# A change to a kernel

A Trainium2 kernel in Tile. Each change is traced through the code before it is run; then its result is given, and at the end why.

## The inputs

From the reference program:

~~~python
D_MODEL = 1024
BATCH = 1
SEQ = 256
DEPTH = 1
RET_HEADS = 4
RET_DK = 256
RET_DV = 512
RET_CHUNK = 128
RET_QK_W = RET_HEADS * RET_DK
RET_V_W = RET_HEADS * RET_DV
ATT_GROUPS = ((128, 1), (512, 4), (2048, 16))
N_ATT_GROUPS = len(ATT_GROUPS)
ATT_HEADS_PER_GROUP = 4
ATT_HEAD_DIM = 128
ATT_GROUP_W = ATT_HEADS_PER_GROUP * ATT_HEAD_DIM
N_ATT_HEADS = N_ATT_GROUPS * ATT_HEADS_PER_GROUP
REL_BUCKETS = 32
REL_MAX_DIST = 2048
D_FF = 4 * D_MODEL
N_BRANCHES = 2
RMS_EPS = 1e-6
GN_EPS = 1e-5
ROPE_BASE = 10000.0
IN_SIZES = ([RET_QK_W, RET_QK_W, RET_V_W, RET_V_W]
            + [ATT_GROUP_W] * (3 * N_ATT_GROUPS)
            + [D_MODEL] * N_BRANCHES)
IN_COLS = sum(IN_SIZES)
IN_OFFSETS = [sum(IN_SIZES[:i + 1]) for i in range(len(IN_SIZES) - 1)]
DEPTH_2 = 2
MLA_HEADS = 8
MLA_NOPE = 64
MLA_ROPE = 32
MLA_V = 64
MLA_Q_RANK = 256
MLA_KV_RANK = 128
Q_BLOCK = 128
POS_MAX_OFFSET = 4096
MLSTM_HEADS = 4
MLSTM_DH = 64
MLSTM_CHUNK = 64
M_INIT = -1e30
TOP_K = 2
def setup_inputs(seed=0):
    out = dict(first_inputs(seed))
    for name, value in second_inputs(seed + 1).items():
        if name != "x":
            out[name + "_2"] = value
    return out
def setup_inputs(seed=0):
    import zlib
    import numpy as np
    out = dict(_drawn_inputs(seed))
    spreads = {}
    factors = {'norm1_g': 3.435,
     'ret_gn_g': 5.767,
     'ret_gn_b': 5.675,
     'norm2_g': 2.747,
     'mla_q_norm_2': 8.0,
     'mla_kv_norm_2': 8.0,
     'mlstm_norm_2': 8.0,
     'ssd_conv_b_2': 8.0,
     'ssd_d_2': 8.0,
     'ssd_norm_2': 6.902,
     'router_group_b_2': 8.0,
     'router_expert_b_2': 7.161}
    for name, (base, spread) in spreads.items():
        noise = np.random.default_rng([zlib.crc32(name.encode()), seed]).standard_normal(out[name].shape)
        drawn = base * np.exp(spread * noise) if base else spread * noise
        out[name] = __import__('jax').numpy.asarray(drawn.astype(out[name].dtype))
    for name, factor in factors.items():
        out[name] = (out[name] * factor).astype(out[name].dtype)
    return out
~~~

## The kernel

This version passes the check below. Parts that the changes do not touch are left out, as marked.

~~~python
import itertools
import math
from contextlib import ExitStack, nullcontext
import numpy as np
import concourse.bass as bass
import concourse.tile as tile
from concourse import mybir
F32 = mybir.dt.float32
F32R = mybir.dt.float32r
I32 = mybir.dt.int32
AF = mybir.ActivationFunctionType
OP = mybir.AluOpType
# ... lines 13 to 15 left out
D = 1024
T = 256
KB = D // 128
RET_H, RET_DK, RET_DV = 4, 256, 512
# ... lines 20 to 23 left out
def host_constants():
# ... lines 25 to 27 left out
    half = RET_DK // 2
# ... lines 29 to 66 left out
class Kern:
    BANKS = {"mm": "X", "acc": "X", "A": "A", "y": "A", "B": "B", "gu": "B"}
    def __init__(self, tc, ctx, I, out):
        self.tc, self.nc, self.I, self.out = tc, tc.nc, I, out
        self.ctx = ctx
        self.cp = ctx.enter_context(tc.tile_pool(name="cp", bufs=1))
        self.ring = ctx.enter_context(tc.tile_pool(name="ring", bufs=3))
        self.xp = ctx.enter_context(tc.tile_pool(name="xp", bufs=2))
# ... lines 75 to 78 left out
        self.gate = self.mark = None
# ... lines 80 to 87 left out
    def ps(self, *shape, tag="sm"):
        tag = next(self.turns) if tag == "sm" else self.BANKS[tag]
        return self.pp.tile(list(shape), F32, name=self.nm("ps"), tag=tag, bufs=4 if tag == "X" else 2)
    def nm(self, s):
        self.n += 1
        return f"{s}_{self.n}"
    def small(self, *shape, tag="s", bufs=None, dt=F32):
        bufs = bufs or (16 if tag in ("s1", "s2", "s4") else 8)
        return self.sm.tile(list(shape), dt, name=self.nm(tag), tag=tag, bufs=bufs)
# ... lines 97 to 117 left out
    def wchunks(self, w, k0, k1, cols, free=None, **own):
        n = sum(c[1] for c in cols)
        step = CH // n
        for kb in range(k0, k1, step):
# ... lines 122 to 136 left out
    def proj_nat(self, xT, w, cols, k0=0, k1=KB, tag="mm", apart=False, free=None):
        n = sum(c[1] for c in cols)
        acc = [self.ps(128, 512, tag=tag) for _ in range(2)]
# ... lines 140 to 153 left out
    def proj_tr(self, xT, w, cols, k0=0, k1=KB, xk0=None, tag="mm", **own):
# ... lines 155 to 157 left out
        acc = [self.ps(128, 2, 256, tag=tag) for _ in range((nb + 1) // 2)]
        for kb, h, l in self.wchunks(w, k0, k1, cols, **own):
# ... lines 160 to 165 left out
    def proj_wide(self, xT, w, kbs, acc, xk0=0, first=True, last=True, hold=0, after=None):
# ... lines 167 to 170 left out
        for i, kb in enumerate(kbs):
# ... lines 172 to 196 left out
        self.nc.gpsimd.tensor_scalar(t, src, scale, eps, op0=OP.mult, op1=OP.add)
        self.nc.gpsimd.tensor_tensor(dst, t, self.mhalf[:, :w] if len(src.shape) == 2 else
                                     self.mhalf[:, :w].rearrange("p (a b) -> p a b", a=src.shape[1]), op=OP.pow)
    def split_to(self, hi, lo, src):
        return self.nc.scalar.activation(hi, src, AF.Copy), self.nc.vector.tensor_sub(lo, src, hi)
# ... lines 202 to 210 left out
    def new_T(self, name):
        return [self.xp.tile([128, KB, 256], F32R, name=self.nm(name), tag="xt", bufs=2) for _ in range(2)]
    def new_x(self, name):
        return self.xp.tile([128, 2, D], F32, name=self.nm(name), tag="xn", bufs=2)
# ... lines 215 to 218 left out
    def setup(self):
# ... lines 220 to 226 left out
        self.p2 = self.cp.tile([128, 118], F32, name="p2")
# ... lines 228 to 248 left out
    def first(self, done):
        nc, I, tc = self.nc, self.I, self.tc
        V, S, G, PE, SY = nc.vector, nc.scalar, nc.gpsimd, nc.tensor, nc.sync
# ... lines 252 to 262 left out
        S.activation(th, c_t, AF.Tanh, scale=0.5)
        V.tensor_scalar(th, th, 1.0, 0.5, op0=OP.add, op1=OP.mult)
        V.tensor_mul(sc, th, c_t)
        rp = ExitStack()
        pa = rp.enter_context(tc.tile_pool(name="pa", bufs=1))
        retT = pa.tile([128, KB, 256], F32, name="retT")
        pr_ = ExitStack()
        pr = pr_.enter_context(tc.tile_pool(name="pr", bufs=2))
# ... lines 271 to 329 left out
        ssq, rstd = self.small(128, 2, tag="s2"), self.small(128, 2, tag="s2")
        for t in range(2):
            stats(x, t, xn, ssq, rstd)
            S.activation(xn[:, t], x[:, t], AF.Copy, scale=rstd[:, t : t + 1])
            for b in range(0, KB, 4):
# ... lines 335 to 339 left out
                else:
                    S.activation(xT[:, b : b + 4, t * 128 : t * 128 + 128], p, AF.Copy)
# ... lines 342 to 345 left out
        a_q = [self.ps(128, 2, 256, tag="mm") for _ in range(2)]
        a_k = [self.ps(128, 2, 256, tag="mm") for _ in range(2)]
        a_v = [self.ps(128, 512) for _ in range(2)]
        ada_cols(0, 0, 1, False)
        for kb in range(KB):
            if kb + 1 < KB:
                ada_cols(0, kb + 1, 1, False)
            tmp = pr.tile([128, 256], F32, name=self.nm("ht"), tag="ht")
            S.activation(tmp, xT[:, kb, :], AF.Identity, scale=mod[:, 8 + kb : 9 + kb], bias=mod[:, kb : kb + 1])
            self.split_to(hT[0][:, kb, :], hT[1][:, kb, :], tmp)
# ... lines 356 to 359 left out
            for j, acc in enumerate((a_q, a_k)):
                for b in range(4):
                    bs = slice(b * 128, b * 128 + 128)
                    self.mm3(acc[b // 2][:, b % 2, :], (hi[:, j, bs], lo[:, j, bs]), xr, kb == 0 and b % 2 == 0, kb == KB - 1 and b % 2 == 1)
            for t in range(2):
                ts = slice(t * 128, t * 128 + 128)
                self.mm3(a_v[t], (hT[0][:, kb, ts], hT[1][:, kb, ts]), (hv[:, 0], lv[:, 0]), kb == 0, kb == KB - 1)
# ... lines 367 to 381 left out
        def vcopy(acc, pool, tag):
            v = pool.tile([128, 2, 512], F32, name=self.nm(tag), tag=tag)
            S.activation(v[:, 0], acc[0], AF.Copy)
            S.activation(v[:, 1], acc[1], AF.Copy)
            return v
        def ret_out(rT, k0):
            for c in range(2):
                acc = self.proj_tr(rT, I["w_ret_out"], [(c * 512, 512)], k0, k0 + 8, xk0=0)
                for j in range(2):
                    dst = retT[:, c * 4 + 2 * j : c * 4 + 2 * j + 2]
                    if k0 == 0:
                        S.activation(dst, acc[j], AF.Copy)
# ... lines 394 to 396 left out
        for h in range(RET_H):
# ... lines 398 to 419 left out
            for j in range(2):
                S.activation(sg[:, 2 * j : 2 * j + 2], a_g[j], AF.Tanh, scale=0.5)
# ... lines 422 to 425 left out
            if h % 2 == 0:
                rT = [pr.tile([128, KB, 256], F32R, name=self.nm("rT"), tag="rT") for _ in range(2)]
            o = [self.ps(128, 512) for _ in range(2)]
# ... lines 429 to 432 left out
            rs = self.small(128, 2, tag="s2")
# ... lines 434 to 437 left out
            self.rsqrt(rs, mv[:, :, 1], 1.0, 1e-5)
            y = pr.tile([128, 2, 512], F32, name=self.nm("y"), tag="y", bufs=1)
            for t in range(2):
                V.tensor_scalar(y[:, t], o[t], mv[:, t, 0:1], rs[:, t : t + 1], op0=OP.subtract, op1=OP.mult)
            r = pr.tile([128, 4, 256], F32, name=self.nm("r"), tag="r", bufs=1)
            for j in range(2):
# ... lines 444 to 448 left out
                for b in range(2):
                    ch = h * 4 + 2 * j + b
                    S.activation(r[:, 2 * j + b], p[:, b], AF.Identity, bias=p1[:, 64 + ch : 65 + ch], scale=p1[:, 48 + ch : 49 + ch])
            V.tensor_mul(r, r, sg)
            o4 = (h % 2) * 4
            self.split_to(rT[0][:, o4 : o4 + 4], rT[1][:, o4 : o4 + 4], r)
            if h % 2 == 1:
                late = (rT, (h - 1) * 4)
            if h == 0:
# ... lines 458 to 469 left out
                self.load_cols(self.p2, I["p2"], 118)
# ... lines 471 to 478 left out
        for g in range(ATT_G):
# ... lines 480 to 485 left out
            for j in range(2):
                S.activation(qT[:, 2 * j : 2 * j + 2].rearrange("p b (t i) -> p (b t) i", i=128), backwards(a[j].rearrange("p b (t i) -> p (b t) i", i=128)),
                             AF.Copy, scale=ATT_D ** -0.5)
            a = self.proj_tr(hT, w_in, [(base + 512, 512)])
            kT = pt.tile([128, 4, 256], F32, name=self.nm("kT"), tag="kT")
            for j in range(2):
                S.activation(kT[:, 2 * j : 2 * j + 2], a[j], AF.Copy)
# ... lines 493 to 497 left out
            for h in range(4):
# ... lines 499 to 505 left out
                S.activation(s[:, 0:256], s[:, 0:256], AF.Exp, bias=nmx[:, h, 1:2], accum_out=den[:, h, 1:2])
                S.activation(s[:, 256:384], s[:, 256:384], AF.Exp, bias=nmx[:, h, 0:1], accum_out=den[:, h, 0:1])
# ... lines 508 to 511 left out
                S.activation(e, p[:, :384], AF.Copy)
                p = self.ps(128, 2, 256)
                hs = slice(h * 128, h * 128 + 128)
# ... lines 515 to 518 left out
            o_all.append(o)
            mx_all.append(mx)
            den_all.append(den)
            for _ in range(2 if g else 1):
# ... lines 523 to 526 left out
        tb = pt.tile([128, KB, 256], F32, name="tb", bufs=1)
        for gate in range(2):
            for c in range(2):
                a = self.proj_tr(hT, w_in, [(6144 + 4608 + gate * D + c * 512, 512)])
                for j in range(2):
                    bs = slice(c * 4 + 2 * j, c * 4 + 2 * j + 2)
                    if gate == 0:
                        t = pt.tile([128, 2, 256], F32, name=self.nm("ta"), tag="s")
                        S.activation(t, a[j], AF.Tanh, scale=0.5)
                        V.scalar_tensor_tensor(retT[:, bs], t, 1.0, retT[:, bs], op0=OP.add, op1=OP.mult)
                    else:
                        S.activation(tb[:, bs], a[j], AF.Tanh, scale=0.5)
# ... lines 539 to 541 left out
        W = [self.small(128, 4, 2, tag="s8") for _ in range(3)]
# ... lines 543 to 554 left out
        for g in range(3):
            V.tensor_mul(W[g], W[g], tot)
            for t in range(2):
                for h in range(4):
                    hs = slice(h * 128, h * 128 + 128)
                    if g == 0:
                        S.activation(att[:, t, hs], o_all[0][:, t, hs], AF.Copy, scale=W[g][:, h, t : t + 1])
# ... lines 562 to 564 left out
        for j in range(2):
# ... lines 566 to 569 left out
            self.split_to(attT[0][:, 2 * j : 2 * j + 2], attT[1][:, 2 * j : 2 * j + 2], p)
        mT = self.new_T("mT")
        for c in range(2):
            a = self.proj_tr(attT, I["w_att_out"], [(c * 512, 512)], 0, 4)
            for j in range(2):
                bs = slice(c * 4 + 2 * j, c * 4 + 2 * j + 2)
                V.scalar_tensor_tensor(tb[:, bs], tb[:, bs], 1.0, a[j], op0=OP.add, op1=OP.mult)
                V.tensor_add(retT[:, bs], retT[:, bs], tb[:, bs])
                S.activation(retT[:, bs], retT[:, bs], AF.Copy, scale=0.5)
                self.split_to(mT[0][:, bs], mT[1][:, bs], retT[:, bs])
# ... lines 580 to 582 left out
        pm = pm_.enter_context(tc.tile_pool(name="pm", bufs=2))
# ... lines 584 to 589 left out
        acc = [[self.ps(128, 512, tag="mm") for _ in range(2)] for _ in range(2)]
        def residual(dst, src, acc, gate, t, ms):
            for c in range(2):
                cs = slice(c * 512, c * 512 + 512)
                tmp = pm.tile([128, 512], F32, name=self.nm("gx"), tag="gx")
                V.tensor_mul(tmp, acc[c][t], gate[:, cs])
                V.tensor_add(dst[:, t, cs], src[:, t, cs], tmp)
                S.activation(junk[:, t, cs], dst[:, t, cs], AF.Square, scale=D ** -0.5, accum_out=ms[:, c : c + 1])
        def rms(rstd, ms):
            t = self.small(128, 1, tag="s1")
            G.tensor_scalar(t, ms[:, 0:1], ms[:, 1:2], 1e-6, op0=OP.add, op1=OP.add)
            G.tensor_tensor(rstd, t, self.mhalf[:, 0:1], op=OP.pow)
        def second_norm(t):
            ms, rstd = self.small(128, 2, tag="s2"), self.small(128, 1, tag="s1")
            residual(x1, x, acc, g1, t, ms)
            rms(rstd, ms)
            ts = slice(t * 128, t * 128 + 128)
            for b in range(0, KB, 4):
                cs = slice(b * 128, b * 128 + 512)
                S.activation(junk[:, t, cs], x1[:, t, cs], AF.Copy, scale=rstd)
                p = self.ps(128, 4, 128)
                tmp = pm.tile([128, 4, 128], F32, name=self.nm("ht"), tag="ht")
# ... lines 612 to 614 left out
                for j in range(4):
                    kb = b + j
                    sh, A = mod[:, 16 + kb : 17 + kb], mod[:, 24 + kb : 25 + kb]
                    if j % 2:
                        V.tensor_scalar(tmp[:, j], p[:, j], A, sh, op0=OP.mult, op1=OP.add)
                    else:
                        S.activation(tmp[:, j], p[:, j], AF.Identity, bias=sh, scale=A)
                self.split_to(h2T[0][:, b : b + 4, ts], h2T[1][:, b : b + 4, ts], tmp)
        self.proj_wide(mT, I["w_o"], list(range(KB)), acc, hold=HI_BUFS - 1, after=second_norm)
        acc = [[self.ps(128, 512) for _ in range(2)] for _ in range(2)]
        nf = D_FF // 512
        def ff1(f):
            a = self.proj_tr(h2T, I["w_ff1"], [(f * 512, 512)], **(dict(pool=pm, wtag="f", bufs=4) if f == 0 else {}))
            hh = [pm.tile([128, 4, 256], F32R, name=self.nm("ffh"), tag=f"ffh{i}") for i in range(2)]
            for j in range(2):
# ... lines 630 to 632 left out
                self.split_to(hh[0][:, 2 * j : 2 * j + 2], hh[1][:, 2 * j : 2 * j + 2], r)
            return hh
        x2 = self.new_x("x2")
        def final(t):
            ms, rstd = self.small(128, 2, tag="s2"), self.small(128, 1, tag="s1")
            residual(x2, x1, acc, g2, t, ms)
            rms(rstd, ms)
            for c in range(2):
                cs = slice(c * 512, c * 512 + 512)
                V.scalar_tensor_tensor(x2[:, t, cs], x2[:, t, cs], rstd, gf[:, cs], op0=OP.mult, op1=OP.mult)
            done(t, x2)
        def ff2(f, hh):
            self.proj_wide(hh, I["w_ff2"], list(range(f * 4, f * 4 + 4)), acc, xk0=f * 4, first=f == 0, last=f == nf - 1,
# ... lines 646 to 654 left out
    def second_setup(self):
        nc, I = self.nc, self.I
        V, S, G, SY = nc.vector, nc.scalar, nc.gpsimd, nc.sync
# ... lines 658 to 664 left out
        self.wr = pc.tile([128, 2, KB, 20], F32, name="wr")
# ... lines 666 to 676 left out
        V.tensor_scalar(kk, kk, big, None, op0=OP.subtract)
# ... lines 678 to 691 left out
        p2 = self.p2
        for l in range(2):
            V.tensor_scalar(p2[:, l * 59 + 3 : l * 59 + 43], p2[:, l * 59 + 3 : l * 59 + 43], 0.5, None, op0=OP.mult)
        self.gw = pc.tile([128, 2, KB, 40], F32, name="gw")
        self.gs = pc.tile([128, 2, 40], F32, name="gs")
        for l in range(2):
            for i in range(2):
                c = l * 59 + 43 + 8 * i
                V.tensor_mul(self.gw[:, l, :, i * 20 : i * 20 + 20], self.wr[:, l], p2[:, c : c + 8].unsqueeze(2).to_broadcast([128, 8, 20]))
            p = self.ps(128, 40)
            for kb in range(KB):
                self.nc.tensor.matmul(p, self.ones, self.gw[:, l, kb], start=kb == 0, stop=kb == KB - 1)
            V.tensor_copy(self.gs[:, l], p)
            V.tensor_add(self.gs[:, l, 20:40], self.gs[:, l, 20:40], self.rows[:, l, 36:56])
        self.sel = pc.tile([48, 16], F32R, name="sel")
# ... lines 707 to 734 stand in the diff
        for cs in half:
            V.scalar_tensor_tensor(r[:, t, cs], r[:, t, cs], rs, b[:, cs], op0=OP.mult, op1=OP.add)
    def layer(self, l, x, xT, rounds, track, done):
        nc, I, tc = self.nc, self.I, self.tc
        V, S, G, PE, SY = nc.vector, nc.scalar, nc.gpsimd, nc.tensor, nc.sync
        w2 = I["w_in_2"][l]
        rows, p2 = self.rows[:, l], self.p2[:, l * 59 : l * 59 + 59]
        st_ = ExitStack()
        pa = st_.enter_context(tc.tile_pool(name=f"mix{self.nm('')}", bufs=2))
# ... lines 744 to 747 left out
        ssq = self.small(128, 2, 2, tag="s4")
        rst = self.small(128, 2, 2, tag="s4")
        G.memset(qn[:, :, 8, 0:64], 0.0)
        for t in range(2):
            S.activation(cn[:, t, 0:256], a[t][:, 0:256], AF.Square, accum_out=ssq[:, t, 0:1])
            S.activation(cn[:, t, 256:384], a[t][:, 256:384], AF.Square, accum_out=ssq[:, t, 1:2])
        V.tensor_scalar(ssq[:, :, 0], ssq[:, :, 0], 1.0 / 256, 1e-6, op0=OP.mult, op1=OP.add)
        V.tensor_scalar(ssq[:, :, 1], ssq[:, :, 1], 1.0 / 128, 1e-6, op0=OP.mult, op1=OP.add)
        G.tensor_tensor(rst, ssq, self.mhalf[:, :4].rearrange("p (a b) -> p a b", a=2), op=OP.pow)
        for t in range(2):
            V.tensor_scalar(cn[:, t, 0:256], a[t][:, 0:256], rst[:, t, 0:1], None, op0=OP.mult)
            V.tensor_scalar(cn[:, t, 256:384], a[t][:, 256:384], rst[:, t, 1:2], None, op0=OP.mult)
            S.activation(qn[:, t, 8, 64:96], a[t][:, 384:416], AF.Copy)
# ... lines 761 to 766 left out
        for t in range(2):
# ... lines 768 to 771 left out
            S.activation(sz[:, t], a[t][:, 16:272], AF.Tanh, scale=0.5)
            V.scalar_tensor_tensor(sz[:, t], sz[:, t], 1.0, a[t][:, 16:272], op0=OP.add, op1=OP.mult)
        cT = [pa.tile([128, 3, 256], F32R, name=self.nm("cT"), tag=f"cT{i}", bufs=1) for i in range(2)]
        for b in range(3):
# ... lines 776 to 778 left out
            tmp = pa.tile([128, 256], F32, name=self.nm("g"), tag="th")
            S.activation(tmp, p[:, 0], AF.Copy, scale=p2[:, b : b + 1])
            self.split_to(cT[0][:, b], cT[1][:, b], tmp)
# ... lines 782 to 785 left out
        S.activation(e, e, AF.Exp, scale=-1.0)
        V.tensor_scalar(z, e, 2.0, None, op0=OP.add)
# ... lines 788 to 793 left out
        V.scalar_tensor_tensor(e, e, 1.0, z, op0=OP.add, op1=OP.mult)
        V.tensor_scalar(e, e, 2.0, None, op0=OP.mult)
        sp = pa.tile([128, 2, 16], F32, name=self.nm("sp"), tag="sp", bufs=1)
        V.scalar_tensor_tensor(sp, v16, 0.0, e, op0=OP.max, op1=OP.add)
# ... lines 798 to 805 left out
        f, b_ = slice(0, 8), slice(8, 16)
# ... lines 807 to 831 left out
        S.activation(us, ur, AF.Copy)
# ... lines 833 to 843 left out
        def conv(j, acc):
# ... lines 845 to 847 left out
            S.activation(xp_[:, :, 2:258], acc, AF.Copy)
            for i, b in enumerate((2 * j, 2 * j + 1)):
                cw = lambda k: p2[:, 3 + k * 6 + b : 4 + k * 6 + b]
                S.activation(zc[:, b], xp_[:, i, 0:256], AF.Identity, scale=cw(0), bias=p2[:, 33 + b : 34 + b])
# ... lines 852 to 860 left out
        for t in range(2):
            ts = slice(t * 128, t * 128 + 128)
            for c in range(2):
                cs = slice(c * 384, c * 384 + 384)
# ... lines 865 to 867 left out
                S.activation(qn[:, t, c * 4 : c * 4 + 4], p[:, :384].rearrange("p (h c) -> p h c", c=96), AF.Copy)
# ... lines 869 to 871 left out
            tt = [self.small(128, 9, 16, tag="rp", bufs=4) for _ in range(4)]
# ... lines 873 to 888 left out
        for t in range(2):
            ts = slice(t * 128, t * 128 + 128)
            p = self.ps(128, 512, tag="A")
            self.mm3(p.rearrange("p (h c) -> p h c", c=64), (cT[0][:, 2, ts], cT[1][:, 2, ts]), (uh[:, :, 64:128], ul[:, :, 64:128]), True, True)
            S.activation(v[:, t], p, AF.Copy)
        qTs, kTs = [], []
        for hp in range(4):
# ... lines 896 to 900 left out
            S.activation(kT[:64], p[:64], AF.Copy)
            V.tensor_copy(kT[64:96], kr[64:96].unsqueeze(1).to_broadcast([32, 2, 256]))
            kTs.append(kT)
        den = pa.tile([128, 2, 8], F32, name=self.nm("den"), tag="den", bufs=1)
        def attend(hp):
# ... lines 906 to 910 left out
            S.activation(qT, p[:96], AF.Copy)
            kT = kTs[hp]
            PTs = []
            for j in range(2):
# ... lines 915 to 918 left out
                mx = self.small(128, 2, tag="s2")
                V.tensor_reduce(mx, p, axis=AX.X, op=OP.max)
                V.tensor_scalar(mx, mx, -(96.0 ** -0.5), None, op0=OP.mult)
                P = pa.tile([128, 2, 256], F32, name=self.nm("P"), tag="cv")
                for t in range(2):
                    S.activation(P[:, t], p[:, t], AF.Exp, bias=mx[:, t : t + 1], scale=96.0 ** -0.5, accum_out=den[:, t, h : h + 1])
                p = self.ps(128, 2, 256, tag="A")
                for s in range(2):
                    for t in range(2):
                        PE.transpose(p[:, s, t * 128 : t * 128 + 128], P[:, t, s * 128 : s * 128 + 128], self.ident)
                PT = pa.tile([128, 2, 256], F32, name=self.nm("PT"), tag="PT")
                S.activation(PT, p, AF.Copy)
                PTs.append(PT)
# ... lines 932 to 942 left out
        def decay(d, kind, h):
# ... lines 944 to 946 left out
            L = pa.tile([128, 384], F32, name=self.nm("L"), tag="L")
            full, half = (0, 1) if d == 0 else (1, 0)
            mb = self.mbF if d == 0 else self.mbB
            hs = slice(128, 256) if d == 0 else slice(0, 128)
            mh = mb[:, 0:128] if d == 0 else mb[:, 128:256]
            V.scalar_tensor_tensor(L[:, 0:256], q, UC[:, full, m : m + 1], mb, op0=OP.subtract, op1=OP.max)
            V.scalar_tensor_tensor(L[:, 256:384], q[:, hs], UC[:, half, m : m + 1], mh, op0=OP.subtract, op1=OP.max)
            S.activation(L, L, AF.Exp, scale=-1.0)
            return L, full, half, hs
        def spread(d, Gm, out, rhs, first, last):
            full, half = (0, 1) if d == 0 else (1, 0)
# ... lines 958 to 960 left out
            PE.matmul(out(t), Gm[:, 256:384], rhs(half), start=False, stop=last)
# ... lines 962 to 965 left out
        def space(h):
            g = h // 2
            if h == 0:
# ... lines 969 to 972 left out
                S.activation(xs, p, AF.Copy)
                for k in range(2):
# ... lines 975 to 978 left out
                    S.activation(cbs[k], p, AF.Copy)
            cb = cbs[g]
            Gs = []
            for d in range(2):
                L, full, half, hs = decay(d, 1, h)
# ... lines 984 to 986 left out
                V.scalar_tensor_tensor(Gm[:, 256:384], cb[:, half, hs], sp[:, half, m : m + 1], L[:, 256:384], op0=OP.mult, op1=OP.mult)
                Gs.append(Gm)
            p = self.ps(128, 2, 64, tag="B")
            hc = slice(h * 64, h * 64 + 64)
# ... lines 991 to 993 left out
        def space_end(g):
            gc = slice(g * 128, g * 128 + 128)
            ssq = self.small(128, 2, tag="s2")
            rst = self.small(128, 2, tag="s2")
            V.tensor_mul(yy[:, :, gc], yy[:, :, gc], sz[:, :, gc])
            for t in range(2):
                S.activation(sz[:, t, gc], yy[:, t, gc], AF.Square, accum_out=ssq[:, t : t + 1])
            self.rsqrt(rst, ssq, 1.0 / 512, 1e-6)
            for t in range(2):
                S.activation(H[:, t, 768 + g * 128 : 896 + g * 128], yy[:, t, gc], AF.Copy, scale=rst[:, t : t + 1])
        a_qk = [self.ps(128, 2, 256, tag="mm") for _ in range(2)]
        a_vo = [self.ps(128, 512, tag="mm") for _ in range(2)]
        qk_ = self.wchunks(w2, 0, KB, [(416, 512)])
        vo_ = self.wchunks(w2, 0, KB, [(928, 512)])
# ... lines 1008 to 1010 left out
        to = pa.tile([128, 2, 256], F32, name=self.nm("to"), tag="to", bufs=1)
        def bulk(i):
            for _ in range(2):
                if i < 4:
                    kb, hw, lw = next(qk_)
                    for b in range(4):
                        bs = slice(b * 128, b * 128 + 128)
                        self.mm3(a_qk[b // 2][:, b % 2, :], (hw[:, bs], lw[:, bs]), (xT[0][:, kb, :], xT[1][:, kb, :]),
                                 kb == 0 and b % 2 == 0, kb == KB - 1 and b % 2 == 1)
                else:
                    kb, hw, lw = next(vo_)
                    for t in range(2):
                        ts = slice(t * 128, t * 128 + 128)
                        self.mm3(a_vo[t], (xT[0][:, kb, ts], xT[1][:, kb, ts]), (hw, lw), kb == 0, kb == KB - 1)
            if i == 3:
                S.activation(mq[:, 0:2], a_qk[0], AF.Copy)
                S.activation(mq[:, 2:4], a_qk[1], AF.Copy, scale=0.125)
            if i == 7:
                for t in range(2):
                    S.activation(v65[:, t, :, 0:64], a_vo[t][:, 0:256].rearrange("p (h c) -> p h c", c=64), AF.Copy)
                    S.activation(to[:, t], a_vo[t][:, 256:512], AF.Tanh, scale=0.5)
        ND = pa.tile([128, 2, 2, 4, 65], F32, name=self.nm("ND"), tag="ND", bufs=1)
        def memory(h):
            hr = slice((h % 2) * 64, (h % 2) * 64 + 64)
# ... lines 1035 to 1038 left out
            S.activation(qk, p, AF.Copy)
            Gs = []
            for d in range(2):
                L, full, half, hs = decay(d, 0, h)
                Gm = pa.tile([128, 384], F32, name=self.nm("G"), tag="G", bufs=3)
                V.tensor_mul(Gm[:, 0:256], qk[:, full], L[:, 0:256])
                V.tensor_mul(Gm[:, 256:384], qk[:, half, hs], L[:, 256:384])
                Gs.append(Gm)
# ... lines 1047 to 1049 left out
            S.activation(ND[:, :, :, h], p, AF.Copy)
        hT = self.new_T("hT")
        r = self.new_x("r1")
        def heads_T(b):
# ... lines 1054 to 1057 left out
            if b >= 4:
                src = pa.tile([128, 256], F32, name=self.nm("tg"), tag="th")
                S.activation(src, p[:, 0], AF.Copy, scale=p2[:, 35 + b : 36 + b])
            self.split_to(hT[0][:, b], hT[1][:, b], src)
        def memory_end(hp):
# ... lines 1063 to 1076 left out
            rs = self.small(128, 2, 2, tag="s4")
# ... lines 1078 to 1081 left out
            S.activation(hh[:, :, 0], hs, AF.Square)
            V.tensor_reduce(va, hh[:, :, 0], axis=AX.X, op=OP.add)
            self.rsqrt(rs, va, 1.0 / 64, 1e-5)
            V.tensor_mul(hs, hs, wide(rs))
            hc = slice(hp * 128, hp * 128 + 128)
# ... lines 1087 to 1089 left out
        acc, wides = [], [int(u[1]) for u in ORDER if u[0] == "W"]
        def wide(b):
            if not acc:
                a = [self.ps(128, 512, tag="mm") for _ in range(4)]
                acc.extend([a[c], a[2 + c]] for c in range(2))
            self.proj_wide(hT, w_out, [b], acc, first=b == wides[0], last=False)
        units = {"A": attend, "B": bulk, "S": space, "M": memory, "E": memory_end, "F": space_end, "T": heads_T, "W": wide}
        for u in ORDER:
            units[u[0]](int(u[1]))
        lg = self.small(128, 2, 20, tag="lg", bufs=1)
        xh = self.new_T("xh")
        xh = [a.rearrange("p a b -> p (a b)").rearrange("p (t d) -> p t d", t=2) for a in xh]
        og = self.small(128, 2, 4, tag="og", bufs=1)
        gm = self.small(128, 2, tag="gm", bufs=1)
# ... lines 1104 to 1113 stand in the diff
            for j in range(4):
                PE.transpose(p[:, j], r[:, t, (4 * c + j) * 128 : (4 * c + j) * 128 + 128], self.ident)
            return lambda: S.activation(rTs[t][:, 4 * c : 4 * c + 4], p, AF.Copy)
        def logits(t):
            p = self.ps(128, 20, tag="B")
# ... lines 1119 to 1126 stand in the diff
            V.scalar_tensor_tensor(lg[:, t], self.gs[:, l, 0:20], nms[t][1][:, 0:1], p, op0=OP.mult, op1=OP.add)
            V.scalar_tensor_tensor(lg[:, t], lg[:, t], rs[t], self.gs[:, l, 20:40], op0=OP.mult, op1=OP.add)
            yield from self.first_max(lg[:, t, 0:4], gm[:, t : t + 1], og[:, t])
            p = self.ps(128, 4, tag="B")
            PE.matmul(p, self.stri, og[:, t], start=True, stop=t == 0)
            if t:
                PE.matmul(p, self.ones, og[:, 0], start=False, stop=True)
            out.append(p)
            V.tensor_tensor_reduce(self.small(128, 4, tag="s8"), self.gbase, og[:, t], 1.0, 0.0, OP.mult, OP.add, place[:, t, 1:2])
        def slots(t, p):
            V.tensor_tensor_reduce(self.small(128, 4, tag="s8"), p, og[:, t], 1.0, 0.0, OP.mult, OP.add, place[:, t, 0:1])
            yield
            yield from self.select(P, place, 0, t)
        def shares(t):
            one, four = lambda: self.small(128, 1, tag="s1"), lambda: self.small(128, 4, tag="s8")
            d, e = (self.small(128, 8, tag="s8") for _ in range(2))
            el4, el, rest, ce, o1, o2 = self.small(128, 4, 4, tag="s32"), four(), four(), four(), four(), four()
            m1, m2, gs, q = one(), one(), one(), one()
            V.tensor_mul(el4, lg[:, t, 4:20].rearrange("p (g e) -> p g e", g=4), og[:, t].unsqueeze(2).to_broadcast([128, 4, 4]))
# ... lines 1146 to 1163 left out
            V.scalar_tensor_tensor(q, m2, 1.0, gs, op0=OP.add, op1=OP.mult)
            yield
            V.scalar_tensor_tensor(ce, o2, m2, o1, op0=OP.mult, op1=OP.add)
            yield
            V.reciprocal(q, q)
            yield
            V.scalar_tensor_tensor(comb[:, t].rearrange("p (g e) -> p g e", g=4), og[:, t].unsqueeze(2).to_broadcast([128, 4, 4]), q,
# ... lines 1171 to 1177 stand in the diff
                next(g, None)
        def mixed(a, b, n=1):
            for _ in a:
                step(b, n)
        comb = self.small(128, 2, 16, tag="comb", bufs=1)
        run = self.held_wide(hT, w_out, LAST, acc)
        self.early = [self.wsplit(self.wraw(*self.gate_up_chunk(l, 0, 2 * j))) for j in range(EARLY)]
        with tc.manual_schedule():
            run(0, 0)
            run(0, 1)
            copy = rows(0, 0)
            run(1, 0)
            copy()
# ... lines 1191 to 1230 stand in the diff
    def first_max(self, src, mx, oh, find=True):
        V = self.nc.vector
        r1 = self.small(128, 1, tag="s1")
        if find:
            V.tensor_reduce(mx, src, axis=AX.X, op=OP.max)
            yield
        V.scalar_tensor_tensor(oh, src, mx, self.rank, op0=OP.is_equal, op1=OP.mult)
        yield
        V.tensor_reduce(r1, oh, axis=AX.X, op=OP.max)
        yield
        V.tensor_scalar(oh, oh, r1, None, op0=OP.is_equal)
        yield
    def select(self, P, place, rd, t):
        V = self.nc.vector
        slot = self.small(128, 1, tag="s1")
        V.tensor_scalar(slot, place[:, t, 0:1], 127.5, 1024.0, op0=OP.is_lt if rd else OP.is_gt, op1=OP.mult)
        yield
        V.scalar_tensor_tensor(slot, slot, place[:, t, 1:2], place[:, t, 0:1], op0=OP.add, op1=OP.add)
        yield
        if rd:
# ... lines 1251 to 1280 stand in the diff
            for t in range(2):
                PE.matmul(p, self.ones, og[:, t], start=t == 0, stop=t == 1)
            V.tensor_reduce(cnt, p, axis=AX.X, op=OP.max)
            V.tensor_max(self.count, self.count, cnt)
        out = self.new_x("mout")
        for rd in range(rounds):
            if rd:
# ... lines 1288 to 1306 stand in the diff
            def shares():
                p = self.ps(128, 4, 4, tag="gu")
                for g in range(4):
                    for t in range(2):
                        PE.matmul(p[:, g], Pf[:, t, g * 128 : g * 128 + 128], comb[:, t, g * 4 : g * 4 + 4],
                                  start=g == 0 and t == 0, stop=g == 3 and t == 1)
                V.tensor_copy(cs_, p[:, :, :])
            def gate_up(i, hh):
                hT = None
                g, e = divmod(i, 4)
                gs_ = slice(g * 128, g * 128 + 128)
                pg = self.ps(128, 512, tag="gu")
                for k0 in range(0, KB, 2):
                    hi, lo = load(*self.gate_up_chunk(l, i, k0))
                    for j in range(2):
                        kb = k0 + j
# ... lines 1323 to 1329 stand in the diff
                S.activation(th, pg[:, 0:256], AF.Silu)
                V.scalar_tensor_tensor(hh, pg[:, 256:512], cs_[:, g, e : e + 1], th, op0=OP.mult, op1=OP.mult)
                return hh, hT
            def turned(hh):
                p = self.ps(128, 2, 128, tag="gu")
                for j in range(2):
                    PE.transpose(p[:, j], hh[:, j * 128 : j * 128 + 128], self.ident)
                hT = [pa.tile([128, 2, 128], F32R, name=self.nm("ehT"), tag=f"ehT{i}") for i in range(2)]
                self.split_to(hT[0], hT[1], p)
                return hT
            def down(i, hT):
                g, e = divmod(i, 4)
                if e == 0:
                    ys[g] = [self.ps(128, 512, tag="y") for _ in range(2)]
                w = [load([(I["w_down"][l, i, j * 128 : j * 128 + 128].unsqueeze(1), 0)], 1, D) for j in range(2)]
                for c in range(2):
                    cs = slice(c * 512, c * 512 + 512)
                    for j in range(2):
                        self.mm3(ys[g][c], (hT[0][:, j], hT[1][:, j]), (w[j][0][:, 0, cs], w[j][1][:, 0, cs]), e == 0 and j == 0, e == 3 and j == 1)
                if e == 3:
                    yh = []
                    for c in range(2):
                        yh.append([pa.tile([128, 512], F32R, name=self.nm("yh"), tag=f"yh{k}") for k in range(2)])
                        self.split_to(yh[c][0], yh[c][1], ys[g][c])
                    ys[g] = yh
            def scatter(g, t):
                for c in range(2):
                    for k in range(2):
                        PE.matmul(acc[c][t], PT[:, g, t * 128 : t * 128 + 128], ys[g][c][k], start=g == 0 and k == 0, stop=g == 3 and k == 1)
# ... lines 1359 to 1364 stand in the diff
                        V.tensor_mul(x[:, t], x[:, t], g1)
                        V.tensor_add(x[:, t], x[:, t], b1)
                    ln2 = self.row(pa, I["ln2_g"][l], D, "lng"), self.row(pa, I["ln2_b"][l], D, "lnb")
                if i == 0:
                    for g in range(0, 4, 2):
                        p = self.ps(128, 2, 256, tag="y")
# ... lines 1371 to 1373 left out
                        S.activation(PT[:, g : g + 2], p, AF.Copy)
# ... lines 1375 to 1380 left out
            for t in range(2):
                scatter(3, t)
                if rd < rounds - 1:
                    for c in range(2):
                        cs = slice(c * 512, c * 512 + 512)
                        V.scalar_tensor_tensor(x[:, t, cs], acc[c][t], 1.0 / ALPHA, x[:, t, cs], op0=OP.mult, op1=OP.add)
                else:
                    self.normalize(out, t, x, [acc[c][t] for c in range(2)], ln2)
                    done(t, out)
        st_.close()
        return out
ALPHA = 4 ** 0.25
CH = 1024
RAW_BUFS = 6
HI_BUFS = 6
ADA_BUFS = 3
ADA_PE = 2
# ... lines 1398 to 1403 stand in the diff
    a = {k: np.asarray(v) for k, v in inp.items()}
    A = np.ascontiguousarray
    blk = lambda v: v.reshape(-1, 128)
    r = {}
    r["x"] = A(a["x"][0])
    r["c"] = A(a["c"][0])
# ... lines 1410 to 1421 left out
    r["p2"] = A(np.concatenate(rows))
# ... lines 1423 to 1432 left out
def build(tc, I, out, part=0):
    nc = tc.nc
    with ExitStack() as ctx:
# ... lines 1436 to 1458 left out
        if part == 2:
# ... lines 1460 to 1462 left out
            k.load_cols(k.p2, I["p2"], 118)
# ... lines 1464 to 1472 left out
        layers = lambda x, rounds, track: k.layer(1, k.layer(0, x, nxt["xT"], rounds, track, turn("y")), nxt["xT"], rounds, track, put(out))
# ... lines 1474 to 1498 left out
~~~

## The check

Each version is built for the chip and then run in the instruction-level simulator with its race detector on. The run must end, and the outputs must be finite and agree with the reference within bounds. A version can fail by a data race, a semaphore race, a deadlock, NaN or inf, wrong values, a read of memory that it has not written, or a refusal by the build. The simulator fills memory that was never written with NaN and refuses most reads of bytes that still belong to an earlier tile. Tile gives a tile its slot at its first write; tiles of one tag take their slots in the order in which the code first writes them, while other ready work may be reordered; a deadlock over slots is found when the kernel is built.

## Change 1, to the kernel above

~~~diff
--- before.py
+++ after.py
@@ -707,28 +707,32 @@
         V.tensor_add(self.sel, self.ident[:48, 0:16], self.ident[:48, 32:48])
         self.count = pc.tile([128, 1], F32, name="count")
         V.memset(self.count, 0.0)
-    def residual2(self, r, t, c, x, acc, sums, nm):
+    def residual2(self, r, t, c, x, acc, sums, nm, _):
         V = self.nc.vector
         cs = slice(c * 512, c * 512 + 512)
         V.scalar_tensor_tensor(r[:, t, cs], x[:, t, cs], ALPHA, acc, op0=OP.mult, op1=OP.add, accum_out=sums[:, c : c + 1])
         if c:
             for i in (1, 0):
                 V.scalar_tensor_tensor(nm[:, i : i + 1], sums[:, 0:1], sums[:, 1:2], self.mean[:, i : i + 1], op0=OP.add, op1=OP.mult)
-    def deviation(self, r, t, acc, nm):
+    def squares(self, r, t, c, acc, _, nm, ssq):
+        self.nc.scalar.activation(acc, r[:, t, c * 512 : c * 512 + 512], AF.Square, scale=1.0 / 32, bias=nm[:, 1:2], accum_out=ssq[:, c : c + 1])
+    def deviation(self, ssq):
         G = self.nc.gpsimd
-        ssq, rs, u = self.small(128, 2, tag="s2"), self.small(128, 1, tag="s1"), self.small(128, 1, tag="s1")
-        for c in range(2):
-            self.nc.scalar.activation(acc[c], r[:, t, c * 512 : c * 512 + 512], AF.Square, scale=1.0 / 32, bias=nm[:, 1:2], accum_out=ssq[:, c : c + 1])
+        rs, u = self.small(128, 1, tag="s1"), self.small(128, 1, tag="s1")
         G.tensor_scalar(u, ssq[:, 0:1], ssq[:, 1:2], 1e-5, op0=OP.add, op1=OP.add)
         G.tensor_tensor(rs, u, self.mhalf[:, 0:1], op=OP.pow)
         return rs
+    def sums(self):
+        return tuple(self.small(128, 2, tag="s2") for _ in range(3))
     def normalize(self, r, t, x, acc, rows):
         V = self.nc.vector
         g, b = rows
-        sums, nm = self.small(128, 2, tag="s2"), self.small(128, 2, tag="s2")
+        sums = self.sums()
         for c in range(2):
-            self.residual2(r, t, c, x, acc[c], sums, nm)
-        rs = self.deviation(r, t, acc, nm)
+            self.residual2(r, t, c, x, acc[c], *sums)
+        for c in range(2):
+            self.squares(r, t, c, acc[c], *sums)
+        nm, rs = sums[1], self.deviation(sums[2])
         half = [slice(c * 512, c * 512 + 512) for c in range(2)]
         for cs in half:
             V.scalar_tensor_tensor(r[:, t, cs], r[:, t, cs], nm[:, 0:1], g[:, cs], op0=OP.add, op1=OP.mult)
@@ -1104,10 +1108,10 @@
         place = self.small(128, 2, 2, tag="pl", bufs=1)
         P = self.P = self.lp.tile([128, 2, 512], F32R, name=self.nm("P"), tag="P", bufs=1)
         half = [slice(c * 512, c * 512 + 512) for c in range(2)]
-        nms, rs, rTs, nr = [], [], [], []
+        nms, rs, rTs, nr, last = [], [], [], [], []
         def rows(t, c):
             if c == 0:
-                nms.append((self.small(128, 2, tag="s2"), self.small(128, 2, tag="s2")))
+                nms.append(self.sums())
                 rTs.append(pa.tile([128, KB, 128], F32, name=self.nm("rT"), tag=("v", "ND")[t], bufs=1))
             self.residual2(r, t, c, x, acc[c][t], *nms[t])
             p = self.ps(128, 4, 128, tag="A")
@@ -1119,8 +1123,10 @@
             for kb in range(KB):
                 PE.matmul(p, rTs[t][:, kb], self.gw[:, l, kb, 0:20], start=kb == 0, stop=kb == KB - 1)
             return p
+        def squares(t, c):
+            self.squares(r, t, c, acc[c][t], *nms[t])
         def deviation(t):
-            rs.append(self.deviation(r, t, [acc[c][t] for c in range(2)], nms[t][1]))
+            rs.append(self.deviation(nms[t][2]))
             nr.append(self.small(128, 1, tag="s1"))
             G.tensor_tensor(nr[t], rs[t], nms[t][1][:, 0:1], op=OP.mult)
         def groups(t, p, out):
@@ -1171,7 +1177,7 @@
                                    ce.unsqueeze(1).to_broadcast([128, 4, 4]), op0=OP.mult, op1=OP.mult)
         def normal(t, c):
             S.activation(r[:, t, half[c]], r[:, t, half[c]], AF.Identity, scale=rs[t], bias=nr[t])
-            S.activation(xh[0][:, t, half[c]], r[:, t, half[c]], AF.Copy)
+            last.append(S.activation(xh[0][:, t, half[c]], r[:, t, half[c]], AF.Copy))
             return lambda: V.tensor_sub(xh[1][:, t, half[c]], r[:, t, half[c]], xh[0][:, t, half[c]])
         def step(g, n=1):
             for _ in range(n):
@@ -1191,40 +1197,43 @@
             copy = rows(0, 1)
             run(1, 1)
             copy()
+            squares(0, 0)
+            squares(0, 1)
             deviation(0)
             copy = rows(1, 0)
             p0 = logits(0)
             copy()
             copy = rows(1, 1)
-            low = [normal(0, 0)]
+            squares(1, 0)
             copy()
             p1 = logits(1)
+            squares(1, 1)
             deviation(1)
             at = []
             for _ in groups(0, p0, at):
                 pass
-            low += [normal(0, 1), normal(1, 0), normal(1, 1)]
+            low = [normal(0, 0), normal(0, 1), normal(1, 0), normal(1, 1)]
             sh = [shares(0), shares(1)]
             step(sh[0], 5)
             mixed(groups(1, p1, at), slots(0, at[0]))
-            xp = [self.ps(128, 512, tag="acc") for _ in range(4)]
-            def gather(t, i):
-                for kb in range(4):
-                    j = PE.matmul(xp[kb], xh[i][:, t, kb * 128 : kb * 128 + 128], P[:, t], start=t == 0 and i == 0, stop=t == 1 and i == 1)
-                return j
-            gather(0, 0)
             low[0]()
-            gather(0, 1)
+            xp = [self.ps(128, 2, 256, tag="acc") for _ in range(4)]
+            for c in range(2):
+                self.gather(xp, xh, P, 0, 0, c)
+            low[1]()
             mixed(slots(1, at[1]), sh[0])
-            gather(1, 0)
-            low[2]()
-            gather(1, 1)
-            low[1]()
-            low[3]()
+            for c in range(2):
+                ends = [last[-1], low[2 + c]()]
+                self.gather(xp, xh, P, 0, 1, c)
             step(sh[0], 30)
             step(sh[1], 30)
         st_.close()
-        return self.moe(l, r, og, comb, place, xh, xp, rounds, track, done)
+        return self.moe(l, r, og, comb, place, xh, xp, ends, rounds, track, done)
+    def gather(self, p, xh, P, hf, t, c):
+        for kb in range(4 * c, 4 * c + 4):
+            for i in range(2):
+                self.nc.tensor.matmul(p[kb // 2][:, kb % 2], xh[i][:, t, kb * 128 : kb * 128 + 128], P[:, t, hf * 256 : hf * 256 + 256],
+                                      start=t == 0 and i == 0 and kb % 2 == 0, stop=t == 1 and i == 1 and kb % 2 == 1)
     def gate_up_chunk(self, l, i, k0):
         ks = slice(k0 * 128, k0 * 128 + 256)
         return [(self.I[n][l, i, ks].rearrange("(k p) n -> p k n", p=128), o) for n, o in (("w_gate", 0), ("w_up", 256))], 2, 512
@@ -1251,30 +1260,34 @@
             V.tensor_scalar(slot, slot, -128.0 * rd, None, op0=OP.add)
         V.tensor_scalar(P[:, t], self.iota, slot, None, op0=OP.is_equal)
         yield
-    def moe(self, l, x, og, comb, place, xh, xp, rounds, track, done):
+    def moe(self, l, x, og, comb, place, xh, xp, ends, rounds, track, done):
         nc, I, tc = self.nc, self.I, self.tc
         V, S, G, PE, SY = nc.vector, nc.scalar, nc.gpsimd, nc.tensor, nc.sync
         p2 = self.p2[:, l * 59 : l * 59 + 59]
         P = self.P
         st_ = ExitStack()
         pa = st_.enter_context(tc.tile_pool(name=f"moe{self.nm('')}", bufs=2))
-        def gather(ready):
-            xg = [pa.tile([128, KB, 512], F32R, name=self.nm("xg"), tag=f"xg{i}", bufs=1) for i in range(2)]
-            for kb in range(KB):
-                ks = slice(kb * 128, kb * 128 + 128)
-                p = ready[kb] if kb < len(ready) else self.ps(128, 512, tag="acc")
-                for t in range(2 if kb >= len(ready) else 0):
-                    for i in range(2):
-                        PE.matmul(p, xh[i][:, t, ks], P[:, t], start=t == 0 and i == 0, stop=t == 1 and i == 1)
-                g, b = p2[:, 43 + kb : 44 + kb], p2[:, 51 + kb : 52 + kb]
-                tmp = pa.tile([128, 512], F32, name=self.nm("tmp"), tag=f"yh{kb % 2}")
-                if kb % 2:
-                    V.tensor_scalar(tmp, p, g, b, op0=OP.mult, op1=OP.add)
-                else:
-                    S.activation(tmp, p, AF.Identity, scale=g, bias=b)
-                self.mark = self.split_to(xg[0][:, kb], xg[1][:, kb], tmp)
-            return xg
-        xg = gather(xp)
+        xg = [pa.tile([128, KB, 512], F32R, name=self.nm("xg"), tag=f"xg{i}", bufs=1) for i in range(2)]
+        def gained(p, hf):
+            for j in range(KB // 2):
+                tmp = pa.tile([128, 2, 256], F32, name=self.nm("tmp"), tag=f"yh{j % 2}")
+                for i in range(2):
+                    kb = 2 * j + i
+                    g, b = p2[:, 43 + kb : 44 + kb], p2[:, 51 + kb : 52 + kb]
+                    if i:
+                        V.tensor_scalar(tmp[:, i], p[j][:, i], g, b, op0=OP.mult, op1=OP.add)
+                    else:
+                        S.activation(tmp[:, i], p[j][:, i], AF.Identity, scale=g, bias=b)
+                kbs, ss = slice(2 * j, 2 * j + 2), slice(hf * 256, hf * 256 + 256)
+                i = self.split_to(xg[0][:, kbs, ss], xg[1][:, kbs, ss], tmp)
+            return i
+        def gather(hf):
+            p = [self.ps(128, 2, 256, tag="acc") for _ in range(4)]
+            for t in range(2):
+                for c in range(2):
+                    self.gather(p, xh, P, hf, t, c)
+            return gained(p, hf)
+        self.mark = gained(xp, 0)
         if track:
             cnt = self.small(128, 1, tag="s1")
             p = self.ps(128, 4, tag="gu")
@@ -1288,19 +1301,18 @@
                 for t in range(2):
                     for _ in self.select(P, place, rd, t):
                         pass
-                xg = gather([])
+                gather(0)
             Pf = P.bitcast(F32)
             cs_ = pa.tile([128, 4, 4], F32, name=self.nm("cslot"), tag="cslot", bufs=1)
             PT = pa.tile([128, 4, 256], F32R, name=self.nm("PT"), tag="PT", bufs=1)
-            acc = [[self.ps(128, 512, tag="acc") for _ in range(2)] for _ in range(2)]
-            ys = {}
+            acc, ys = [], {}
             count = itertools.count()
             def load(parts, nkb, n):
                 i = next(count)
                 if self.early:
                     return self.early.pop(0)
                 far = HI_BUFS + RAW_BUFS <= i < HI_BUFS + RAW_BUFS + FAR_BUFS
-                self.gate = self.mark if i < HI_BUFS else None
+                self.gate = ends if i < EARLY + FREE else self.mark if i < EARLY + HI_BUFS else None
                 w = self.wsplit(self.wraw(parts, nkb, n, **(dict(pool=pa, tag="far", bufs=FAR_BUFS) if far else {})))
                 self.gate = None
                 return w
@@ -1323,7 +1335,7 @@
                         self.mm3(pg, (xg[0][:, kb, gs_], xg[1][:, kb, gs_]), (hi[:, j], lo[:, j]), kb == 0, kb == KB - 1)
                     if k0 == 0 and hh is not None:
                         hT = turned(hh)
-                    if k0 == 2 and i == 0:
+                    if k0 == 6 and i == 0:
                         shares()
                 th = pa.tile([128, 256], F32, name=self.nm("th"), tag="th")
                 hh = pa.tile([128, 256], F32, name=self.nm("hh"), tag="hh")
@@ -1359,6 +1371,9 @@
             hh = None
             for i in range(16):
                 hh, hT = gate_up(i, hh)
+                if i == SECOND:
+                    gather(1)
+                    acc += [[self.ps(128, 512, tag="acc") for _ in range(2)] for _ in range(2)]
                 if i == 1 and rd == 0:
                     g1, b1 = self.row(pa, I["ln1_g"][l], D, "lng"), self.row(pa, I["ln1_b"][l], D, "lnb")
                     for t in range(2):
@@ -1398,6 +1413,8 @@
 FAR_BUFS = 5
 G1_FREE = 1
 EARLY = 4
+FREE = 2
+SECOND = 1
 ORDER = "A0 B0 S0 B1 A1 B2 S1 B3 A2 B4 S2 B5 A3 B6 S3 F0 B7 T0 F1 M0 M1 W0 T1 T2 M2 T3 E0 M3 W1 T6 T4 E1 T7 W2 W3 W6 W7 T5".split()
 LAST = [4, 5]
 def layout(inp):
~~~

### Trace

1. Diff inventory, in order.
   - `residual2` gains an unused `_`; `squares` is split out of `deviation`; `sums()` makes three `s2` tiles; `normalize` uses them.
   - In `layer`, a list `last` is added, and `rows` takes `self.sums()`.
   - A local `squares(t, c)` is added; `deviation(t)` now passes `nms[t][2]`.
   - `normal` records its ScalarE copy in `last`.
   - The manual schedule moves `squares` and `normal`. `xp` becomes four `[128, 2, 256]` tiles of tag "acc" (X), and the gather covers all eight `kb` for slot half 0, in `c` steps.
   - A method `gather(p, xh, P, hf, t, c)` is added.
   - `moe` gets `ends`, one `xg` pair, `gained`, and `gather(hf)`; `self.mark` is set once.
   - `acc` starts empty; `load` gates by `ends`, then `mark`; `shares()` moves to `k0 == 6`.
   - `gather(1)` and the `acc` tiles come at `i == SECOND`. Constants `FREE = 2` and `SECOND = 1` are added.

2. The sums tuple. `sums()` gives `(sums, nm, ssq)`. `residual2(..., acc, sums, nm, _)` receives three values by `*sums`, and `squares(r, t, c, acc, _, nm, ssq)` takes the same three. `nm` is written when `c` is 1. In `normalize` both `residual2` calls precede both `squares` calls. In the schedule, `squares(0, 0)` follows `rows(0, 1)`, and `squares(1, 0)` follows `rows(1, 1)`. `ssq` columns 0 and 1 are both accumulated before `deviation` reads them: `squares(1, 1)` stands just before `deviation(1)`. Three `s2` tiles per `t` make six of a ring of 16. Every name is bound and written before its read.

3. `squares` writes its main output into `acc`, a PSUM tile of F32. ScalarE may write 4-byte dtypes to PSUM, and `residual2` has already read that tile. Legal.

4. `rs` and `nr` before `normal`. `deviation(0)` precedes `normal(0, 0)` and `deviation(1)` precedes `normal(1, 0)`. The moved `low = [normal(0, 0), normal(0, 1), normal(1, 0), normal(1, 1)]` follows both. Each `normal` writes `xh[0][:, t, half[c]]` at once by ScalarE, and returns a lambda. That lambda alone writes `xh[1][:, t, half[c]]`. So after this line all of `xh[0]` is written and none of `xh[1]`.

5. Does `P[:, 0]` exist for the first gather? `mixed(groups(1, p1, at), slots(0, at[0]))` advances `slots` once per yield of `groups`, which yields four times through `first_max`. Next 1: the reduction into `place`. Next 2: `slot`. Next 3: the sum. Next 4, with `rd` 0: `V.tensor_scalar(P[:, t], self.iota, slot, ...)`. `P[:, 0]` is written in time.

6. The lines that feed the first gather are, in order:
   `low[0]()`
   `xp = [self.ps(128, 2, 256, tag="acc") for _ in range(4)]`
   `for c in range(2): self.gather(xp, xh, P, 0, 0, c)`
   `low[1]()`
   Trip `c = 0`: `kb` runs 0 to 3, and for `i` in 0, 1 the stationary operand is `xh[i][:, 0, kb * 128 : kb * 128 + 128]`, columns 0 to 511. `xh[0]` there comes from `normal(0, 0)`, `xh[1]` from `low[0]()`. Written.
   Trip `c = 1`: `kb` runs 4 to 7, columns 512 to 1023. First `kb = 4, i = 0`: `xh[0][:, 0, 512:640]`, written by `normal(0, 1)`. Then `kb = 4, i = 1`: `xh[1][:, 0, 512:640]`. Who has written it?

7. The only printed writer of `xh[1][:, 0, 512:1024]` is `low[1]()`, the lambda with `t = 0`, `half[1]`. It stands after the loop. Could an earlier call do it? `low[0]()` writes only `half[0]`, columns 0 to 511. `normal` itself writes only `r` and `xh[0]`. `xh` is a fresh `new_T("xh")` viewed as `[128, 2, 1024]`, and nothing between that and the gather writes `xh[1]` otherwise. In the old code the gather before `low[1]()` touched only `kb` 0 to 3, so the late `low[1]()` was harmless there.

8. Could Tile order the write first? Dependencies follow program order: the matmul is traced first, so the later `tensor_sub` becomes a write after read and waits for the matmul. The order is thus fixed wrong on every schedule. What lies in those bytes? `xh[1]` took its slot at its first write, `low[0]()`. The tag "xt" has two slots and the preceding pair of that tag is `hT`, so columns 512 to 1023 of `t = 0` still hold bytes of an earlier tile. The simulator refuses such a read; had they been unwritten they would be NaN.

9. The second half of the tokens: `mixed(slots(1, at[1]), sh[0])` exhausts `slots(1)`, so `P[:, 1]` is written. Then for `c = 0`, `low[2]()` precedes `gather(..., 0, 1, 0)`; for `c = 1`, `low[3]()` precedes `gather(..., 0, 1, 1)`. This part is in order, and `ends` binds two instructions as the old `mark` tuple did.

10. Accumulation in `gather`. Bank `kb // 2` holds two 256-column halves, 2 KiB. `start` is true only for the even `kb` at `t = 0, i = 0`; the odd half's first matmul finds its bits cleared and overwrites, as the Trainium skill's PSUM page allows for disjoint columns in one bank. `t = 1` accumulates. Consistent.

11. `moe`. `xg` half 0 holds slots 0 to 255, groups 0 and 1, used by `i` 0 to 7. `gather(1)` at `i == 1` fills slots 256 to 511 before `i = 8`. X has four banks: `xp` is consumed by `gained(xp, 0)`, then the four of `gather(1)`, then the four of `acc`, each set released before the next. `acc` is filled after `i = 1`, and group 0's `ys` is complete only with `down(3)`. `tmp` of 2 KiB under `yh0` and `yh1` equals the size of `yh`. `gained` reads one bank from ScalarE and VectorE, which Tile serializes.

12. Gates. `i` 0 to 3 return `early`; 4 and 5 take `ends`; 6 to 9 take `mark`. Both exist before the first `load`. How `wraw` and `wsplit` use the gate is in left-out lines, so nothing is rested on it. `shares()` at `k0 == 6` still precedes the read of `cs_`.

13. Weighing: the PSUM layout, tags and sums hold. The one fault is certain on any schedule: the matmul with `kb = 4, i = 1, t = 0` reads `xh[1]` before `low[1]()` writes it, in the first layer of the second part. The forecast is a refused read of bytes not yet written by their tile.

Verdict before the run: it reads memory that it has not written, or goes out of bounds (chance of passing: 4 in 100).

### Result

The version read memory that it had not written, or went out of bounds.

~~~text
RuntimeError: Attempt to read data for sbuf tensor xh_1384_8188 (id: 1142) accessed memory that's potentially conflicting with
  - hT_1175_7310 (line 212, 
~~~

## Trying a fix

Steps 6 to 8 found it: `xh_1384_8188` is the second tile of the `xh` pair, `xh[1]`, and `hT_1175_7310` (line 212, `new_T`) the slot's earlier owner; the message is cut there. Each `low[c]()` has to precede the gather of its half, as for `t = 1`.

~~~diff
--- before.py
+++ after.py
@@ -1217,9 +1217,8 @@
             step(sh[0], 5)
             mixed(groups(1, p1, at), slots(0, at[0]))
-            low[0]()
             xp = [self.ps(128, 2, 256, tag="acc") for _ in range(4)]
             for c in range(2):
+                low[c]()
                 self.gather(xp, xh, P, 0, 0, c)
-            low[1]()
             mixed(slots(1, at[1]), sh[0])
             for c in range(2):
~~~

Trip 0 now reads columns 0 to 511 of `xh[1]` after `low[0]()`, trip 1 reads 512 to 1023 after `low[1]()`, and the loop for `t = 1` already has this order. No tile, bank or instruction is added. What remains is a second fault hidden behind this read: the gates on `ends` and `mark` pass through left-out lines, and `gather(1)` with the late `acc` tiles has not yet run. The PSUM counts hold, so a pass is likely. Chance of passing: 86 in 100.

The patched version passed the check.

The run confirms in the simulator that the read of `xh[1]` now follows its write, and that nothing else fails there in the changed code that it ran; the patched version was not run on a chip. The patch cures the fault with no more order than needed: each half waits for its own `low[c]()`. It gives up no part of the change, and `low[0]()` may stand after the `xp` line, as that line writes nothing and a tile takes its slot at its first write.

## Why change 1 failed

The rule that decides the case is the checker's, stated in the check: most reads of bytes that still belong to an earlier tile are refused, and this matmul's read of `xh[1]` is one of them. Before the change, the gather ahead of `low[1]()` covered only `kb` 0 to 3, and the other `kb` came in `moe`, after every `low`.

By the code a chip would be harmed too: the product would take stale `hT` data as the low part, by an amount that cannot be told here (not run).

The trace in hindsight. The forecast before the run of change 1 was right. Steps 6 and 7 decided it, and step 8's earlier owner, `hT`, is the tile in the message. The recount of step 5 agrees: four yields of `first_max` bring `slots(0)` to the write of `P[:, 0]`. Step 12 left the use of the gate in `wraw` and `wsplit` open, since those lines are left out, and said so; its load numbers hold for the first round, which starts with four entries in `early`; in any later round `early` is empty and `count` starts anew, so loads 0 to 5 take `ends`. The pass of the patched version, which differs from the failing one only in the place of `low[0]()` and `low[1]()`, bears out in the simulator the PSUM halves of step 10 and the slots of step 11.

To carry over. When a gather is widened to more column blocks, check for each block and each high or low part that the call which writes it stands earlier in program order, above all where the write sits in a deferred lambda.
